# A change to a kernel

A Trainium2 kernel in Tile. Each change is traced through the code before it is run; then its result is given, and at the end why.

## The inputs

From the reference program:

~~~python
D_MODEL = 1024
BATCH = 1
SEQ = 512
DEPTH = 2
N_A_LAYERS = DEPTH // 2
N_B_LAYERS = DEPTH - N_A_LAYERS
CHUNK = 128
A_WIDTH = D_MODEL
A_GROUPS = 8
A_GROUP_DIM = A_WIDTH // A_GROUPS
HEAD_DIM = 64
N_Q_HEADS = D_MODEL // HEAD_DIM
N_KV_HEADS = 4
GQA_GROUP = N_Q_HEADS // N_KV_HEADS
WINDOW = 128
BLOCK = 128
D_FF = 2816
CONV_WIDTH = 3
PLE_DIM = 256
EPS = 1e-6
kernel_name = "yoco_gmlp_swa_sink_hybrid"
_drawn_inputs = setup_inputs
def setup_inputs(seed: int = 0) -> dict:
    key = jax.random.key(seed)
    ks = jax.random.split(key, 26)
    f32 = jnp.float32
    def nrm(k, shape, scale):
        return jax.random.normal(k, shape, f32) * scale
    def gain(k, shape):
        return 1.0 + 0.02 * jax.random.normal(k, shape, f32)
    d = D_MODEL
    return {
        "x": nrm(ks[0], (BATCH, SEQ, d), 1.0),
        "p": nrm(ks[1], (DEPTH, BATCH, SEQ, PLE_DIM), 1.0),
        "norm_mix": gain(ks[2], (DEPTH, d)),
        "norm_ffn": gain(ks[3], (DEPTH, d)),
        "norm_ple": gain(ks[4], (DEPTH, d)),
        "norm_kv": gain(ks[5], (d,)),
        "norm_final": gain(ks[6], (d,)),
        "a_w_in": nrm(ks[7], (N_A_LAYERS, d, 2 * A_WIDTH), d ** -0.5),
        "a_norm_v": gain(ks[8], (N_A_LAYERS, A_WIDTH)),
        "a_w_s": nrm(ks[9], (N_A_LAYERS, A_GROUPS, CHUNK, CHUNK), CHUNK ** -0.5),
        "a_b_s": 1.0 + nrm(ks[10], (N_A_LAYERS, A_GROUPS, CHUNK), 0.02),
        "a_w_out": nrm(ks[11], (N_A_LAYERS, A_WIDTH, d), A_WIDTH ** -0.5),
        "w_kv": nrm(ks[12], (d, 2 * N_KV_HEADS * HEAD_DIM), d ** -0.5),
        "b_w_q": nrm(ks[13], (N_B_LAYERS, d, N_Q_HEADS * HEAD_DIM), d ** -0.5),
        "b_sinks": nrm(ks[14], (N_B_LAYERS, N_Q_HEADS), 0.5),
        "b_w_o": nrm(ks[15], (N_B_LAYERS, N_Q_HEADS * HEAD_DIM, d), (N_Q_HEADS * HEAD_DIM) ** -0.5),
        "f_w_up": nrm(ks[16], (DEPTH, d, 2 * D_FF), d ** -0.5),
        "f_conv_w": nrm(ks[17], (DEPTH, CONV_WIDTH, 2 * D_FF), CONV_WIDTH ** -0.5),
        "f_conv_b": nrm(ks[18], (DEPTH, 2 * D_FF), 0.01),
        "f_w_down": nrm(ks[19], (DEPTH, D_FF, d), D_FF ** -0.5),
        "ple_w_in": nrm(ks[20], (DEPTH, PLE_DIM, d), PLE_DIM ** -0.5),
        "ple_w_gate": nrm(ks[21], (DEPTH, d, d), d ** -0.5),
        "ple_b_gate": nrm(ks[22], (DEPTH, d), 0.01),
    }
def setup_inputs(seed=0):
    import zlib
    import numpy as np
    out = dict(_drawn_inputs(seed))
    spreads = {}
    factors = {'norm_mix': 3.428,
     'norm_ffn': 3.746,
     'norm_ple': 64.0,
     'norm_kv': 8.0,
     'norm_final': 7.486,
     'a_norm_v': 7.98,
     'a_b_s': 5.419,
     'b_sinks': 22.768,
     'f_conv_b': 7.294,
     'ple_b_gate': 64.0}
    for name, (base, spread) in spreads.items():
        noise = np.random.default_rng([zlib.crc32(name.encode()), seed]).standard_normal(out[name].shape)
        drawn = base * np.exp(spread * noise) if base else spread * noise
        out[name] = __import__('jax').numpy.asarray(drawn.astype(out[name].dtype))
    for name, factor in factors.items():
        out[name] = (out[name] * factor).astype(out[name].dtype)
    return out
~~~

## The kernel

This version passes the check below.

~~~python
from contextlib import ExitStack
import concourse.bass as bass
import concourse.tile as tile
from concourse import mybir
from concourse._compat import with_exitstack
from concourse.masks import make_identity
F32 = mybir.dt.float32
F32R = mybir.dt.float32r
AF = mybir.ActivationFunctionType
ALU = mybir.AluOpType
P = 128
D = 1024
S = 512
KD = D // P
NC = S // P
FF = 2816
NJ = FF // P
PARTS = [(0, 8), (8, 15), (15, 22)]
SLOTS = 9
HEADS = 16
HD = 64
GROUPS = 4
GQ = HEADS // GROUPS
EPS = 1e-6
FAR = 1e37
FILL = {2: (1, 0), 3: (1, 1), 5: (2, 0), 7: (2, 1), 9: (3, 0), 11: (3, 1)}
VEC = {}
_at = 0
for _name, _n in [
    ("norm_mix", 2 * KD), ("norm_ffn", 2 * KD), ("norm_ple", 2 * KD), ("norm_kv", KD),
    ("norm_final", KD), ("a_norm_v", KD), ("conv_w", 2 * 3 * 2 * NJ), ("conv_b", 2 * 2 * NJ),
    ("ple_b_gate", 2 * KD),
]:
    VEC[_name] = _at
    _at += _n
NVEC = _at
UNIT = 1024
WBUFS = 4
FIRST = [(0, 2), (2, 4), (4, 8)]
@with_exitstack
def tile_yoco(ctx: ExitStack, tc: tile.TileContext, t, out: bass.AP):
    nc = tc.nc
    const = ctx.enter_context(tc.tile_pool(name="const", bufs=1))
    hp = ctx.enter_context(tc.tile_pool(name="hp", bufs=1))
    xp = ctx.enter_context(tc.tile_pool(name="xp", bufs=1))
    ap = ctx.enter_context(tc.tile_pool(name="arena", bufs=1))
    wp = ctx.enter_context(tc.tile_pool(name="wp", bufs=1))
    mp = ctx.enter_context(tc.tile_pool(name="mp", bufs=1))
    tp = ctx.enter_context(tc.tile_pool(name="tp", bufs=2))
    mmp = ctx.enter_context(tc.tile_pool(name="mmp", bufs=8, space=bass.MemoryType.PSUM))
    def psum(name):
        return mmp.tile([P, S], F32, tag="mm", name=name)
    pieces = []
    def plan(ap_, n, cols, own=None):
        if own and len(own) > 1:
            m = n // len(own)
            cuts = [(q * m, m) for q in range(len(own))]
        else:
            m = n if n <= UNIT else (n // cols + 1) // 2 * cols
            cuts = [(0, m), (m, n - m)] if m < n else [(0, n)]
        pieces.append((ap_, n, cuts, own))
    def plan_cols(w, n_chunks, kk, cols=256, k0=0):
        for c in range(n_chunks):
            plan(w[c, :, k0 * cols : (k0 + kk) * cols], kk * cols, cols)
    def plan_ffn(l):
        for i, (j0, j1) in enumerate(PARTS):
            if i == 0:
                plan_cols(t["w_up"][l], j1, KD)
            else:
                plan_cols(t["w_up"][l, j0 + 1 : j1], j1 - j0 - 1, KD)
            if i + 1 < len(PARTS):
                plan_cols(t["w_up"][l, j1 : j1 + 1], 1, KD)
            else:
                plan(t["pT"][l], 2 * S, S, own=[(mp, "m4", "m5")])
                plan_cols(t["w_pin"][l], 2, 4)
            plan_cols(t["w_down"][l], 4, j1 - j0, k0=j0)
    for k0, k1 in FIRST:
        plan(t["w_v"][0, :, k0 * 256 : k1 * 256], (k1 - k0) * 256, 256)
    plan_cols(t["w_v"][1:], 3, KD)
    plan_cols(t["w_u"], 4, KD)
    plan_cols(t["w_out"], 4, KD)
    plan_ffn(0)
    plan_cols(t["w_gate"][0], 4, KD)
    plan_cols(t["w_kv"][0:1], 1, KD)
    plan_cols(t["w_q"][0:1], 1, KD)
    plan_cols(t["w_kv"][1:2], 1, KD)
    plan_cols(t["w_q"][1:4], 3, KD)
    plan_cols(t["w_o"], 4, KD)
    plan_ffn(1)
    plan_cols(t["w_gate"][1], 2, KD)
    free = [j % SLOTS for j in range(NJ, NJ + 8)]
    for c in range(2):
        plan(t["w_gate"][1, 2 + c], 2 * UNIT, 256,
             own=[(ap, f"ah{q}", f"al{q}") for q in free[4 * c : 4 * c + 4]])
    units = [(i, q, lo, n) for i, p in enumerate(pieces) for q, (lo, n) in enumerate(p[2])]
    raws, ready = {}, {}
    state = {"raw": 0, "unit": 0, "next": 0, "tags": [0, 1, 2], "turn": 0, "pt": 0}
    def load(upto):
        while state["raw"] < min(upto, len(pieces)):
            j = state["raw"]
            a, m = pieces[j][:2]
            tags = state["tags"]
            r = wp.tile([P, 2 * UNIT], F32, tag=f"r{tags[state['turn'] % len(tags)]}", bufs=1, name=f"wraw{j}")
            state["turn"] += 1
            nc.sync.dma_start(r[:, :m], a)
            raws[j] = r
            state["raw"] += 1
    def pump(upto):
        while state["unit"] < min(upto, len(units)):
            i, q, lo, n = units[state["unit"]]
            load(i + 1)
            u = state["unit"]
            own = pieces[i][3]
            if own:
                pool, *tags = own[q]
                wh, wl = (pool.tile([P, n], F32R, tag=tg, name=f"own{u}_{tg}") for tg in tags)
            else:
                wh = wp.tile([P, UNIT], F32R, tag="wh", bufs=WBUFS, name=f"wh{u}")
                wl = wp.tile([P, UNIT], F32R, tag="wl", bufs=WBUFS, name=f"wl{u}")
            src = raws[i][:, lo : lo + n]
            nc.scalar.copy(wh[:, :n], src)
            nc.vector.tensor_sub(wl[:, :n], src, wh[:, :n].bitcast(F32))
            ready[u] = (wh, wl, n)
            state["unit"] += 1
    def take():
        u = state["next"]
        pump(u + 1)
        state["next"] += 1
        return ready.pop(u)
    def chunk(cols, kk, ahead=WBUFS):
        pump(state["next"] + ahead)
        parts = []
        while len(parts) < kk:
            wh, wl, n = take()
            parts += [(wh, wl, j * cols) for j in range(n // cols)]
        assert len(parts) == kk
        return parts
    def mm3(ps, parts, xs, c0, n=P, first=True, last=True):
        for k, ((wh, wl, off), (xh, xl)) in enumerate(zip(parts, xs)):
            a, b = off + c0, off + c0 + n
            st = first and k == 0
            en = last and k == len(parts) - 1
            nc.tensor.matmul(ps, wh[:, a:b], xh, start=st, stop=False)
            nc.tensor.matmul(ps, wh[:, a:b], xl, start=False, stop=False)
            nc.tensor.matmul(ps, wl[:, a:b], xh, start=False, stop=en)
    def mm3t(ps, xs, parts, c0, n, tok, first=True, last=True):
        for k, ((wh, wl, off), (xh, xl)) in enumerate(zip(parts, xs)):
            a, b = off + c0, off + c0 + n
            s = slice(tok * P, (tok + 1) * P)
            st = first and k == 0
            en = last and k == len(parts) - 1
            nc.tensor.matmul(ps, xh[:, s], wh[:, a:b], start=st, stop=False)
            nc.tensor.matmul(ps, xl[:, s], wh[:, a:b], start=False, stop=False)
            nc.tensor.matmul(ps, xh[:, s], wl[:, a:b], start=False, stop=en)
    vec = const.tile([P, NVEC], F32, name="vec")
    nc.sync.dma_start(vec, t["vec"])
    def v(name, i):
        c = VEC[name] + i
        return vec[:, c : c + 1]
    h = [hp.tile([P, S], F32, tag=f"h{k}", name=f"h{k}") for k in range(KD)]
    for i, (k0, k1) in enumerate(FIRST):
        load(i + 1)
        for k in range(k0, k1):
            nc.sync.dma_start(h[k], t["xT"][k])
    ones = const.tile([P, P], F32, name="ones")
    nc.vector.memset(ones, 1.0 / D)
    eps = const.tile([P, 1], F32, name="eps")
    nc.vector.memset(eps, EPS)
    def split_scaled(src, g, hi, lo):
        nc.scalar.activation(hi, src, AF.Copy, scale=g)
        nc.vector.scalar_tensor_tensor(lo, src, g, hi.bitcast(F32), op0=ALU.mult, op1=ALU.subtract)
    def split(src, hi, lo):
        nc.scalar.copy(hi, src)
        nc.vector.tensor_sub(lo, src, hi.bitcast(F32))
    def xtiles(pool, pre, tags):
        res = []
        for k in range(KD):
            hi = pool.tile([P, S], F32R, tag=f"{tags}h{k}", name=f"{pre}h{k}")
            lo = pool.tile([P, S], F32R, tag=f"{tags}l{k}", name=f"{pre}l{k}")
            res.append((hi, lo))
        return res
    class Norm:
        def __init__(self, name, gains):
            self.name = name
            self.xs = [(xtiles(pool, f"{name}{i}", tags), g) for i, (pool, tags, g) in enumerate(gains)]
            self.acc = None
        def split(self, k, i):
            xs, g = self.xs[i]
            split_scaled(h[k], g(k), *xs[k])
        def square(self, k):
            sq = tp.tile([P, S], F32, tag="sq", name=f"{self.name}sq{k}")
            nc.scalar.activation(sq, h[k], AF.Square)
            if self.acc is None:
                self.acc = sq
            else:
                acc = tp.tile([P, S], F32, tag="acc", name=f"{self.name}acc{k}")
                nc.gpsimd.tensor_add(acc, self.acc, sq)
                self.acc = acc
        def take(self, k):
            self.split(k, 0)
            self.square(k)
        def rstd(self):
            ps = psum(f"{self.name}ms")
            nc.tensor.matmul(ps, ones, self.acc, start=True, stop=True)
            std = tp.tile([P, S], F32, tag="sq", name=f"{self.name}std")
            nc.scalar.activation(std, ps, AF.Sqrt, bias=eps)
            r = tp.tile([P, S], F32, tag="rstd", name=f"{self.name}rstd")
            nc.vector.reciprocal(r, std)
            return r
        def rstd_tok(self):
            ps = psum(f"{self.name}mst")
            for c in range(NC):
                nc.tensor.matmul(ps[:, c : c + 1], self.acc[:, c * P : (c + 1) * P], ones[:, 0:1],
                                 start=True, stop=True)
            std = tp.tile([P, NC], F32, tag="stdt", bufs=1, name=f"{self.name}stdt")
            nc.scalar.activation(std, ps[:, :NC], AF.Sqrt, bias=eps)
            r = tp.tile([P, NC], F32, tag="rstdt", bufs=1, name=f"{self.name}rstdt")
            nc.vector.reciprocal(r, std)
            return r
    def slope(hd):
        return 2.0 ** (-8.0 * (hd + 1) / HEADS)
    def gain(name, l=0):
        return lambda k: v(name, l * KD + k)
    def dense_add(xs, kk, norm, take_next=True):
        for c in range(4):
            parts = chunk(256, kk)
            for j in range(2):
                m = 2 * c + j
                ps = psum(f"d{m}")
                mm3(ps, parts, xs, j * P)
                nc.vector.tensor_add(h[m], h[m], ps)
                if norm is not None:
                    norm.take(m)
    def ffn(l, norm, nxt):
        xs = norm.xs[0][0]
        rstds = []
        def up(j):
            parts = chunk(256, KD)
            cs = []
            for s in range(2):
                ps = psum(f"up{j}_{s}")
                mm3(ps, parts, xs, s * P)
                if not rstds:
                    rstds.append(norm.rstd())
                hs = tp.tile([P, S], F32, tag="hs", name=f"hs{j}_{s}")
                nc.vector.tensor_mul(hs, ps, rstds[0])
                col = s * NJ + j
                cw = [v("conv_w", (l * 3 + i) * 2 * NJ + col) for i in range(3)]
                c = tp.tile([P, S], F32, tag=f"c{s}", name=f"c{j}_{s}")
                nc.scalar.activation(c, hs, AF.Identity, bias=v("conv_b", l * 2 * NJ + col), scale=cw[2])
                nc.vector.scalar_tensor_tensor(c[:, 1:], hs[:, : S - 1], cw[1], c[:, 1:], op0=ALU.mult, op1=ALU.add)
                nc.vector.scalar_tensor_tensor(c[:, 2:], hs[:, : S - 2], cw[0], c[:, 2:], op0=ALU.mult, op1=ALU.add)
                cs.append(c)
            a = tp.tile([P, S], F32, tag="sg", name=f"a{j}")
            nc.scalar.activation(a, cs[0], AF.Silu)
            nc.vector.tensor_mul(a, a, cs[1])
            hi = ap.tile([P, S], F32R, tag=f"ah{j % SLOTS}", name=f"ah{j}")
            lo = ap.tile([P, S], F32R, tag=f"al{j % SLOTS}", name=f"al{j}")
            split(a, hi, lo)
            return hi, lo
        act = [up(0)]
        pe = None
        for i, (j0, j1) in enumerate(PARTS):
            act += [up(j) for j in range(j0 + 1, j1)]
            last = j1 == NJ
            if last:
                pe = ple_in(l)
            nact = [] if last else [up(j1)]
            dense_add(act, j1 - j0, nxt if last else None)
            act = nact
        return pe
    def ple_in(l):
        pw = chunk(S, 2)
        px = [(a[:, o : o + S], b[:, o : o + S]) for a, b, o in pw]
        pe = []
        for c in range(2):
            parts = chunk(256, 4)
            for q in range(2):
                pq = mp.tile([P, 2, S], F32, tag=f"m{2 * c + q}", name=f"pe{c}_{q}")
                for j in range(2):
                    ps = psum(f"pin{c}_{q}_{j}")
                    mm3(ps, parts[2 * q : 2 * q + 2], px, j * P)
                    nc.scalar.copy(pq[:, j, :], ps)
                    pe.append(pq[:, j, :])
        return pe
    def ple(l, norm, nxt, pe):
        xs = norm.xs[0][0]
        rstd = None
        for c in range(4):
            parts = chunk(256, KD)
            for j in range(2):
                m = 2 * c + j
                ps = psum(f"gate{m}")
                mm3(ps, parts, xs, j * P)
                if rstd is None:
                    rstd = norm.rstd()
                z = tp.tile([P, S], F32, tag="hs", name=f"z{m}")
                nc.vector.tensor_mul(z, ps, rstd)
                sg = tp.tile([P, S], F32, tag="sg", name=f"gs{m}")
                nc.scalar.activation(sg, z, AF.Sigmoid, bias=v("ple_b_gate", l * KD + m))
                nc.vector.tensor_mul(sg, sg, pe[m])
                nc.vector.tensor_add(h[m], h[m], sg)
                nxt.take(m)
    n0 = Norm("n0", [(xp, "x", gain("norm_mix", 0))])
    xs = n0.xs[0][0]
    vps = [psum(f"v0_{c}") for c in range(NC)]
    for k0, k1 in FIRST:
        parts = chunk(256, k1 - k0, ahead=1)
        for k in range(k0, k1):
            n0.split(k, 0)
        for k in range(k0, k1):
            for c in range(NC):
                mm3t(vps[c][:, :256], xs[k : k + 1], parts[k - k0 : k - k0 + 1], 0, 256, c, k == 0, k == KD - 1)
    for k in range(KD):
        n0.square(k)
    ident = const.tile([P, P], F32, name="ident")
    make_identity(nc, ident)
    far = const.tile([P, 2 * P], F32, name="far")
    nc.gpsimd.iota(far, pattern=[[1, 2 * P]], base=-P, channel_multiplier=-1,
                   allow_small_or_imprecise_dtypes=True)
    nc.gpsimd.affine_select(out=far, in_=far, pattern=[[-1, 2 * P]], compare_op=ALU.is_ge,
                            fill=-FAR, base=P, channel_multiplier=1)
    nc.gpsimd.affine_select(out=far, in_=far, pattern=[[1, 2 * P]], compare_op=ALU.is_ge,
                            fill=-FAR, base=-1, channel_multiplier=-1)
    qscale = const.tile([P, KD], F32, name="qscale")
    for hd in range(HEADS):
        nc.gpsimd.memset(qscale[hd % 2 * HD : (hd % 2 + 1) * HD, hd // 2 : hd // 2 + 1], 1.0 / (8.0 * slope(hd)))
    wsT = mp.tile([P, 8, P], F32, tag="m4", name="wsT")
    nc.scalar.dma_start(wsT, t["wsT"])
    bS = mp.tile([P, 8, P], F32, tag="m5", name="bS")
    nc.scalar.dma_start(bS.rearrange("p a b -> p (a b)"), t["b_s"].partition_broadcast(P))
    sink = const.tile([P, HEADS], F32, name="sink")
    nc.scalar.dma_start(sink, t["sinks"].partition_broadcast(P))
    nc.gpsimd.affine_select(out=wsT, in_=wsT, pattern=[[0, 8], [1, P]], compare_op=ALU.is_ge,
                            fill=0.0, base=0, channel_multiplier=-1)
    rt = n0.rstd_tok()
    zv = [mp.tile([P, D], F32, tag=f"m{c}", name=f"zv{c}") for c in range(NC)]
    ssv = const.tile([P, NC, 4], F32, name="ssv")
    rstd = None
    for q in range(4):
        if q:
            parts = chunk(256, KD)
        for c in range(NC):
            if q:
                ps = psum(f"v{q}_{c}")
                mm3t(ps[:, :256], xs, parts, 0, 256, c)
            else:
                ps = vps[c]
            z = zv[c][:, q * 256 : (q + 1) * 256]
            nc.scalar.activation(z, ps[:, :256], AF.Gelu_apprx_tanh, scale=rt[:, c : c + 1])
            sq = tp.tile([P, S], F32, tag="sq", name=f"vsq{q}_{c}")
            nc.scalar.activation(sq[:, :256], z, AF.Square, accum_out=ssv[:, c, q : q + 1])
        if q == 0:
            rstd = n0.rstd()
    rv = const.tile([P, NC], F32, name="rv")
    nc.vector.tensor_reduce(rv, ssv, axis=mybir.AxisListType.X, op=ALU.add)
    nc.scalar.activation(rv, rv, AF.Sqrt, bias=eps, scale=1.0 / D)
    nc.vector.reciprocal(rv, rv)
    for c in range(NC):
        nc.vector.tensor_scalar_mul(zv[c], zv[c], rv[:, c : c + 1])
    us = []
    for c in range(4):
        parts = chunk(256, KD)
        for j in range(2):
            m = 2 * c + j
            ps = psum(f"u{m}")
            mm3(ps, parts, xs, j * P)
            z = tp.tile([P, S], F32, tag="hs", name=f"uz{m}")
            nc.vector.tensor_mul(z, ps, rstd)
            u = tp.tile([P, S], F32, tag="sg", name=f"u{m}")
            nc.scalar.activation(u, z, AF.Gelu_apprx_tanh)
            sp = psum(f"s{m}")
            for b in range(NC):
                nc.tensor.matmul(sp[:, b * P : (b + 1) * P], zv[b][:, m * P : (m + 1) * P], wsT[:, m, :],
                                 start=True, stop=True)
            s = tp.tile([P, S], F32, tag="c0", name=f"s{m}")
            nc.vector.scalar_tensor_tensor(
                s.rearrange("p (b t) -> p b t", b=NC), sp.rearrange("p (b t) -> p b t", b=NC), v("a_norm_v", m),
                bS[:, m : m + 1, :].to_broadcast([P, NC, P]), op0=ALU.mult, op1=ALU.add)
            nc.vector.tensor_mul(u, u, s)
            hi = ap.tile([P, S], F32R, tag=f"ah{m}", name=f"ush{m}")
            lo = ap.tile([P, S], F32R, tag=f"al{m}", name=f"usl{m}")
            split(u, hi, lo)
            us.append((hi, lo))
    nf = Norm("nf0", [(xp, "x", gain("norm_ffn", 0))])
    dense_add(us, KD, nf)
    npl = Norm("np0", [(xp, "x", gain("norm_ple", 0))])
    pe = ffn(0, nf, npl)
    nm = Norm("n1", [(ap, "a", gain("norm_kv")), (xp, "x", gain("norm_mix", 1))])
    ple(0, npl, nm, pe)
    xkv, xq = nm.xs[0][0], nm.xs[1][0]
    at = ctx.enter_context(tc.tile_pool(name="at", bufs=1))
    kh = [mp.tile([P, 2, S], F32R, tag=f"m{j}", name=f"kh{j}") for j in range(2)]
    kl = [mp.tile([P, 2, S], F32R, tag=f"m{2 + j}", name=f"kl{j}") for j in range(2)]
    sides = [slice(0, HD), slice(HD, P)]
    parts = chunk(256, KD)
    kps = []
    for j in range(2):
        ps = psum(f"k{j}")
        mm3(ps, parts, xkv, j * P)
        kps.append(ps)
        for k in range(4 * j, 4 * j + 4):
            nm.split(k, 1)
    rt = nm.rstd_tok()
    rstd = nm.rstd()
    def queries(parts, g, j):
        ps = psum(f"q{g}_{j}")
        mm3(ps, parts, xq, j * P)
        qf = tp.tile([P, S], F32, tag="sq", name=f"qf{g}_{j}")
        m = 2 * g + j
        nc.vector.scalar_tensor_tensor(qf, ps, qscale[:, m : m + 1], rstd, op0=ALU.mult, op1=ALU.mult)
        qs = []
        for e in range(2):
            q = tp.tile([P, S], F32R, tag=("hs", "sg", "c0", "c1")[2 * j + e], name=f"q{g}_{j}_{e}")
            me, it = sides[e], sides[1 - e]
            nc.scalar.copy(q[me, :], qf[me, :])
            nc.vector.tensor_sub(q[it, :], qf[me, :], q[me, :].bitcast(F32))
            qs.append(q)
        return qs
    parts = chunk(256, KD)
    state["tags"] = [0, 1]
    qs = {0: queries(parts, 0, 0)}
    for j in range(2):
        kf = tp.tile([P, S], F32, tag="acc", name=f"kf{j}")
        nc.vector.tensor_mul(kf, kps[j], rstd)
        for e in range(2):
            me = sides[e]
            for side in (me, sides[1 - e]):
                nc.scalar.copy(kh[j][side, e, :], kf[me, :])
            for side in sides:
                nc.vector.tensor_sub(kl[j][side, e, :], kf[me, :], kh[j][me, e, :].bitcast(F32))
    qs[0] += queries(parts, 0, 1)
    vt = wp.tile([P, 2, NC, 256], F32R, tag="r2", bufs=1, name="vt")
    def values(parts, c):
        ps = psum(f"vv{c}")
        mm3t(ps[:, :256], xkv, parts, 0, 256, c)
        nc.scalar.activation(vt[:, 0, c, :], ps[:, :256], AF.Copy, scale=rt[:, c : c + 1])
        nc.vector.scalar_tensor_tensor(vt[:, 1, c, :], ps[:, :256], rt[:, c : c + 1], vt[:, 0, c, :].bitcast(F32),
                                       op0=ALU.mult, op1=ALU.subtract)
    o2 = [[ap.tile([P, S], F32R, tag=f"a{x}{m}", name=f"o{x}{m}") for x in "hl"] for m in range(KD)]
    steps = [(g, n) for g in range(GROUPS) for n in range(NC)]
    live = {}
    def scores(i):
        g, n = steps[i]
        k0 = 0 if n else P
        nk = 2 * P - k0
        t0 = (n - 1) * P + k0
        pr = mp.tile([P, GQ, 2 * P], F32, tag=f"m{4 + i % 2}", name=f"pr{i}")
        mx = at.tile([P, GQ], F32, tag="mx", bufs=2, name=f"mx{i}")
        for e in range(GQ):
            if e % 2 == 0:
                sc = psum(f"sc{i}_{e}")
            o = sc[:, (e % 2) * 256 : (e % 2) * 256 + nk]
            q = qs[g][e][:, n * P : (n + 1) * P]
            nc.tensor.matmul(o, q, kh[g // 2][:, g % 2, t0 : t0 + nk], start=True, stop=False)
            nc.tensor.matmul(o, q, kl[g // 2][:, g % 2, t0 : t0 + nk], start=False, stop=True)
            hd = GQ * g + e
            nc.vector.tensor_tensor_reduce(out=pr[:, e, :nk], in0=far[:, k0:], in1=o, scale=slope(hd),
                                           scalar=sink[:, hd : hd + 1], op0=ALU.add, op1=ALU.max,
                                           accum_out=mx[:, e : e + 1])
        neg = at.tile([P, GQ], F32, tag="neg", bufs=2, name=f"neg{i}")
        nc.vector.tensor_scalar_mul(neg, mx, -1.0)
        sm = at.tile([P, GQ], F32, tag="sm", bufs=2, name=f"sm{i}")
        for e in range(GQ):
            nc.scalar.activation(pr[:, e, :nk], pr[:, e, :nk], AF.Exp, bias=neg[:, e : e + 1],
                                 accum_out=sm[:, e : e + 1])
        ds = at.tile([P, GQ], F32, tag="ds", bufs=2, name=f"ds{i}")
        nc.vector.tensor_add(ds, sink[:, GQ * g : GQ * (g + 1)], neg)
        nc.scalar.activation(ds, ds, AF.Exp)
        live[i] = (pr, nk, sm, ds)
    def weights(i):
        pr, nk, sm, ds = live[i]
        nc.vector.tensor_add(ds, ds, sm)
        nc.vector.reciprocal(ds, ds)
        dg = tp.tile([P, GQ, P], F32, tag="acc", name=f"dg{i}")
        for e in range(GQ):
            nc.gpsimd.tensor_scalar_mul(dg[:, e, :], ident, ds[:, e : e + 1])
        live[i] = (pr, nk, dg)
    def turn(i):
        pr, nk, dg = live[i]
        pts = []
        for b in range(nk // P):
            tr = psum(f"tr{i}_{b}")
            for e in range(GQ):
                nc.tensor.matmul(tr[:, e * P : (e + 1) * P], pr[:, e, b * P : (b + 1) * P], dg[:, e, :],
                                 start=True, stop=True)
            q = state["pt"] = (state["pt"] + 1) % 3
            pool, tag = (ap, f"{SLOTS - 1}") if q == 2 else (at, f"{q}")
            ph = pool.tile([P, S], F32R, tag=f"ah{tag}", name=f"ph{i}_{b}")
            pl = pool.tile([P, S], F32R, tag=f"al{tag}", name=f"pl{i}_{b}")
            split(tr, ph, pl)
            pts.append((ph, pl))
        live[i] = pts
    def mix(i):
        g, n = steps[i]
        pts = live.pop(i)
        ps = psum(f"pv{i}")
        for b, (ph, pl) in enumerate(pts):
            c = n - len(pts) + 1 + b
            vh, vl = (vt[:, x, c, g * HD : (g + 1) * HD] for x in range(2))
            end = b == len(pts) - 1
            nc.tensor.matmul(ps[:HD, :], vh, ph, start=b == 0, stop=False)
            nc.tensor.matmul(ps[:HD, :], vh, pl, start=False, stop=False)
            nc.tensor.matmul(ps[:HD, :], vl, ph, start=False, stop=end)
        cols = slice(n * P, (n + 1) * P)
        for e in range(GQ):
            oh, ol = o2[2 * g + e // 2]
            src = ps[:HD, e * P : (e + 1) * P]
            nc.scalar.copy(oh[sides[e % 2], cols], src)
            nc.vector.tensor_sub(ol[sides[e % 2], cols], src, oh[sides[e % 2], cols].bitcast(F32))
    box = {}
    def fill(i):
        if i < 2:
            if i == 0:
                box["v"] = chunk(256, KD)
            for c in (2 * i, 2 * i + 1):
                values(box["v"], c)
        elif i in FILL:
            g, j = FILL[i]
            if j == 0:
                box["q"] = chunk(256, KD)
                qs[g] = []
            qs[g] += queries(box["q"], g, j)
        elif 14 <= i <= 16:
            m = i - 14
            if m % 2 == 0:
                box[m // 2] = chunk(256, KD)
            ps = psum(f"o{m}")
            mm3(ps, box[m // 2][:6], o2[:6], m % 2 * P, last=False)
            box[f"o{m}"] = ps
    last = len(steps)
    for i in range(last + 2):
        if i < last:
            scores(i)
        fill(i)
        if 0 <= i - 2:
            mix(i - 2)
        if 0 <= i - 1 < last:
            turn(i - 1)
        if i < last:
            weights(i)
    state["tags"] = [0, 1, 2]
    nf = Norm("nf1", [(xp, "x", gain("norm_ffn", 1))])
    for c in range(4):
        parts = box[c] if c in box else chunk(256, KD)
        for m in (2 * c, 2 * c + 1):
            ps = box.get(f"o{m}")
            if ps is None:
                ps = psum(f"o{m}")
                mm3(ps, parts, o2, m % 2 * P)
            else:
                mm3(ps, parts[6:], o2[6:], m % 2 * P, first=False)
            nc.vector.tensor_add(h[m], h[m], ps)
            nf.take(m)
    npl = Norm("np1", [(xp, "x", gain("norm_ple", 1))])
    pe = ffn(1, nf, npl)
    xs = npl.xs[0][0]
    parts, rstd = [], None
    N = S // 2
    for hf in range(2):
        cols = slice(hf * N, (hf + 1) * N)
        xc = [(a[:, cols], b[:, cols]) for a, b in xs]
        ms, acc = None, None
        for m in range(KD):
            if hf == 0 and m % 2 == 0:
                parts.append(chunk(256, KD))
            ps = psum(f"gate{hf}_{m}")[:, :N]
            mm3(ps, parts[m // 2], xc, m % 2 * P)
            if rstd is None:
                rstd = npl.rstd()
            z = tp.tile([P, N], F32, tag="hs", name=f"z{hf}_{m}")
            nc.vector.tensor_mul(z, ps, rstd[:, cols])
            sg = tp.tile([P, N], F32, tag="sg", name=f"gs{hf}_{m}")
            nc.scalar.activation(sg, z, AF.Sigmoid, bias=v("ple_b_gate", KD + m))
            nc.vector.tensor_mul(sg, sg, pe[m][:, cols])
            nc.vector.tensor_add(h[m][:, cols], h[m][:, cols], sg)
            sq = tp.tile([P, N], F32, tag="sq", name=f"fsq{hf}_{m}")
            nc.scalar.activation(sq, h[m][:, cols], AF.Square)
            if m == 0 or m == KD - 1:
                nacc = sq
            else:
                nacc = tp.tile([P, N], F32, tag="acc", name=f"facc{hf}_{m}")
                nc.gpsimd.tensor_add(nacc, acc, sq)
            if m == KD - 1:
                ms = psum(f"fms{hf}")[:, :N]
                nc.tensor.matmul(ms, ones, acc, start=True, stop=False)
                nc.tensor.matmul(ms, ones, nacc, start=False, stop=True)
            acc = nacc
        std = tp.tile([P, N], F32, tag="c0", name=f"fstd{hf}")
        nc.scalar.activation(std, ms, AF.Sqrt, bias=eps)
        fr = tp.tile([P, N], F32, tag="c1", name=f"frstd{hf}")
        nc.vector.reciprocal(fr, std)
        for c in range(4):
            y = wp.tile([P, 2, N], F32, tag="r0" if c % 2 else "r1", bufs=1, name=f"y{hf}_{c}")
            for j in range(2):
                m = 2 * c + j
                nc.vector.scalar_tensor_tensor(y[:, j, :], h[m][:, cols], v("norm_final", m), fr,
                                               op0=ALU.mult, op1=ALU.mult)
            (nc.sync if c % 2 else nc.scalar).dma_start(
                out[2 * c : 2 * c + 2, :, cols].rearrange("k p s -> p k s"), y)
def _layout(inputs):
    import numpy as np
    a = {k: np.asarray(x) for k, x in inputs.items()}
    def rows(w):
        return w.reshape(w.shape[0] // P, P, w.shape[1]).transpose(1, 0, 2)
    def cols(w, n=256):
        r = rows(w)
        return r.reshape(P, r.shape[1], -1, n).transpose(2, 0, 1, 3).reshape(w.shape[1] // n, P, -1)
    def per_feature(x):
        return x.reshape(-1, P).T
    o = {}
    o["xT"] = a["x"][0].T.reshape(KD, P, S)
    o["pT"] = np.stack([rows(a["p"][l, 0].T) for l in range(2)])
    o["vec"] = np.concatenate(
        [per_feature(a[n]) for n in ("norm_mix", "norm_ffn", "norm_ple", "norm_kv", "norm_final", "a_norm_v",
                                     "f_conv_w", "f_conv_b", "ple_b_gate")], axis=1)
    o["wsT"] = a["a_w_s"][0].transpose(2, 0, 1)
    o["b_s"] = a["a_b_s"][0].reshape(-1)
    o["sinks"] = a["b_sinks"][0]
    o["w_u"] = cols(a["a_w_in"][0][:, :D])
    o["w_v"] = cols(a["a_w_in"][0][:, D:])
    o["w_out"] = cols(a["a_w_out"][0])
    up = []
    for l in range(2):
        w = a["f_w_up"][l]
        g, u = (rows(x).reshape(P, KD, NJ, P) for x in (w[:, :FF], w[:, FF:]))
        up.append(np.stack([g, u], axis=3).transpose(2, 0, 1, 3, 4).reshape(NJ, P, -1))
    o["w_up"] = np.stack(up)
    o["w_down"] = np.stack([cols(a["f_w_down"][l]) for l in range(2)])
    o["w_pin"] = np.stack([cols(a["ple_w_in"][l]).reshape(2, 2, P, -1).transpose(0, 2, 1, 3).reshape(2, P, -1)
                           for l in range(2)])
    o["w_gate"] = np.stack([cols(a["ple_w_gate"][l]) for l in range(2)])
    o["w_kv"] = cols(a["w_kv"])
    o["w_q"] = cols(a["b_w_q"][0])
    o["w_o"] = cols(a["b_w_o"][0])
    return {k: np.ascontiguousarray(x) for k, x in o.items()}
def kernel(**inputs):
    import numpy as np
    import concourse.bacc as bacc
    from concourse.bass_utils import run_bass_kernel_spmd
    nc = bacc.Bacc("TRN2", target_bir_lowering=False, num_devices=1)
    arrays, args = {}, {}
    for name, a in _layout(inputs).items():
        arrays[f"in_{name}"] = a
        args[name] = nc.dram_tensor(f"in_{name}", a.shape, mybir.dt.from_np(a.dtype), kind="ExternalInput").ap()
    out = nc.dram_tensor("out_0", (KD, P, S), F32, kind="ExternalOutput").ap()
    with tile.TileContext(nc) as tc:
        tile_yoco(tc, args, out)
    r = run_bass_kernel_spmd(nc, [arrays], core_ids=[0])
    y = np.asarray(r.results[0]["out_0"])
    return np.ascontiguousarray(y.reshape(D, S).T).reshape(1, S, D)
~~~

## The check

Each version is built for the chip and then run in the instruction-level simulator with its race detector on. The run must end, and the outputs must be finite and agree with the reference within bounds. A version can fail by a data race, a semaphore race, a deadlock, NaN or inf, wrong values, a read of memory that it has not written, or a refusal by the build. The simulator fills memory that was never written with NaN and refuses most reads of bytes that still belong to an earlier tile. Tile gives a tile its slot at its first write; tiles of one tag take their slots in the order in which the code first writes them, while other ready work may be reordered; a deadlock over slots is found when the kernel is built. The race detector takes semaphore waits and drains, with what follows from them, as order. Queue order serves between TensorE's matmuls and transposes, except in the row-tile case below; on another engine it does not order a compute instruction's write after an earlier compute instruction's read, whatever the distance. It also counts as data races, when nothing orders them, two engines on one PSUM bank and 32-partition quadrant, reads included; two matmuls from different row tiles of one tiling mode into one bank and quadrant; and two Pool instructions in which different Q7 cores both read or both write the same 16 partitions, the cores being counted from each operand's start partition. A wait on an engine's compute instruction covers its earlier compute instructions. Most reads of SBUF or PSUM bytes last written under another tensor's name are refused, padding included.

## Change 1, to the kernel above

~~~diff
--- before.py
+++ after.py
@@ -36,7 +36,7 @@
 NVEC = _at
 UNIT = 1024
 WBUFS = 4
-FIRST = [(0, 2), (2, 4), (4, 8)]
+FIRST = [(0, 1), (1, 2), (2, 4), (4, 8)]
 @with_exitstack
 def tile_yoco(ctx: ExitStack, tc: tile.TileContext, t, out: bass.AP):
     nc = tc.nc
@@ -163,9 +163,13 @@
         for k in range(k0, k1):
             nc.sync.dma_start(h[k], t["xT"][k])
     ones = const.tile([P, P], F32, name="ones")
-    nc.vector.memset(ones, 1.0 / D)
-    eps = const.tile([P, 1], F32, name="eps")
-    nc.vector.memset(eps, EPS)
+    nc.vector.memset(ones, 1.0)
+    mean = const.tile([P, 1], F32, name="mean")
+    nc.vector.memset(mean, 1.0 / D)
+    minus_half = const.tile([P, NC], F32, name="minus_half")
+    nc.vector.memset(minus_half, -0.5)
+    ident = const.tile([P, P], F32, name="ident")
+    make_identity(nc, ident)
     def split_scaled(src, g, hi, lo):
         nc.scalar.activation(hi, src, AF.Copy, scale=g)
         nc.vector.scalar_tensor_tensor(lo, src, g, hi.bitcast(F32), op0=ALU.mult, op1=ALU.subtract)
@@ -199,24 +203,30 @@
         def take(self, k):
             self.split(k, 0)
             self.square(k)
+        def begin(self):
+            ps = psum(f"{self.name}ms")
+            for c in range(NC):
+                nc.tensor.matmul(ps[:, c : c + 1], self.acc[:, c * P : (c + 1) * P], mean, start=True, stop=True)
+            self.rt = inv_root(ps[:, :NC], self.name)
+            return self.rt
         def rstd(self):
-            ps = psum(f"{self.name}ms")
-            nc.tensor.matmul(ps, ones, self.acc, start=True, stop=True)
-            std = tp.tile([P, S], F32, tag="sq", name=f"{self.name}std")
-            nc.scalar.activation(std, ps, AF.Sqrt, bias=eps)
             r = tp.tile([P, S], F32, tag="rstd", name=f"{self.name}rstd")
-            nc.vector.reciprocal(r, std)
+            nc.scalar.copy(r, spread(self.rt, NC, self.name))
             return r
-        def rstd_tok(self):
-            ps = psum(f"{self.name}mst")
-            for c in range(NC):
-                nc.tensor.matmul(ps[:, c : c + 1], self.acc[:, c * P : (c + 1) * P], ones[:, 0:1],
-                                 start=True, stop=True)
-            std = tp.tile([P, NC], F32, tag="stdt", bufs=1, name=f"{self.name}stdt")
-            nc.scalar.activation(std, ps[:, :NC], AF.Sqrt, bias=eps)
-            r = tp.tile([P, NC], F32, tag="rstdt", bufs=1, name=f"{self.name}rstdt")
-            nc.vector.reciprocal(r, std)
-            return r
+    def inv_root(ms, name, scale=1.0):
+        n = ms.shape[1]
+        m = const.tile([P, n], F32, tag=f"ms{n}", bufs=2, name=f"{name}m")
+        nc.vector.tensor_scalar(m, ms, scale, EPS, op0=ALU.mult, op1=ALU.add)
+        r = const.tile([P, n], F32, tag=f"rt{n}", bufs=2, name=f"{name}rt")
+        nc.gpsimd.tensor_tensor(r, m, minus_half[:, :n], op=ALU.pow)
+        return r
+    def spread(r, n, name):
+        dg = tp.tile([P, n, P], F32, tag="acc", name=f"{name}dg")
+        ps = psum(f"{name}sp")
+        for c in range(n):
+            nc.vector.tensor_scalar_mul(dg[:, c, :], ident, r[:, c : c + 1])
+            nc.tensor.matmul(ps[:, c * P : (c + 1) * P], ones, dg[:, c, :], start=True, stop=True)
+        return ps[:, : n * P]
     def slope(hd):
         return 2.0 ** (-8.0 * (hd + 1) / HEADS)
     def gain(name, l=0):
@@ -236,14 +246,16 @@
         rstds = []
         def up(j):
             parts = chunk(256, KD)
-            cs = []
+            pss, cs = [], []
             for s in range(2):
                 ps = psum(f"up{j}_{s}")
                 mm3(ps, parts, xs, s * P)
-                if not rstds:
-                    rstds.append(norm.rstd())
+                pss.append(ps)
+                if j == 0:
+                    rstds.append((norm.begin, norm.rstd)[s]())
+            for s, ps in enumerate(pss):
                 hs = tp.tile([P, S], F32, tag="hs", name=f"hs{j}_{s}")
-                nc.vector.tensor_mul(hs, ps, rstds[0])
+                nc.vector.tensor_mul(hs, ps, rstds[1])
                 col = s * NJ + j
                 cw = [v("conv_w", (l * 3 + i) * 2 * NJ + col) for i in range(3)]
                 c = tp.tile([P, S], F32, tag=f"c{s}", name=f"c{j}_{s}")
@@ -288,14 +300,17 @@
         rstd = None
         for c in range(4):
             parts = chunk(256, KD)
+            pss = []
+            for j in range(2):
+                ps = psum(f"gate{c}_{j}")
+                mm3(ps, parts, xs, j * P)
+                pss.append(ps)
+                if c == 0:
+                    rstd = (norm.begin, norm.rstd)[j]()
             for j in range(2):
                 m = 2 * c + j
-                ps = psum(f"gate{m}")
-                mm3(ps, parts, xs, j * P)
-                if rstd is None:
-                    rstd = norm.rstd()
                 z = tp.tile([P, S], F32, tag="hs", name=f"z{m}")
-                nc.vector.tensor_mul(z, ps, rstd)
+                nc.vector.tensor_mul(z, pss[j], rstd)
                 sg = tp.tile([P, S], F32, tag="sg", name=f"gs{m}")
                 nc.scalar.activation(sg, z, AF.Sigmoid, bias=v("ple_b_gate", l * KD + m))
                 nc.vector.tensor_mul(sg, sg, pe[m])
@@ -313,8 +328,17 @@
                 mm3t(vps[c][:, :256], xs[k : k + 1], parts[k - k0 : k - k0 + 1], 0, 256, c, k == 0, k == KD - 1)
     for k in range(KD):
         n0.square(k)
-    ident = const.tile([P, P], F32, name="ident")
-    make_identity(nc, ident)
+    def gate_values(q):
+        parts = chunk(256, KD)
+        res = []
+        for c in range(NC):
+            if c % 2 == 0:
+                ps = psum(f"v{q}_{c}")
+            res.append(ps[:, c % 2 * 256 : c % 2 * 256 + 256])
+            mm3t(res[c], xs, parts, 0, 256, c)
+        return res
+    vps = {0: [ps[:, :256] for ps in vps], 1: gate_values(1)}
+    rt = n0.begin()
     far = const.tile([P, 2 * P], F32, name="far")
     nc.gpsimd.iota(far, pattern=[[1, 2 * P]], base=-P, channel_multiplier=-1,
                    allow_small_or_imprecise_dtypes=True)
@@ -326,36 +350,28 @@
     for hd in range(HEADS):
         nc.gpsimd.memset(qscale[hd % 2 * HD : (hd % 2 + 1) * HD, hd // 2 : hd // 2 + 1], 1.0 / (8.0 * slope(hd)))
     wsT = mp.tile([P, 8, P], F32, tag="m4", name="wsT")
-    nc.scalar.dma_start(wsT, t["wsT"])
+    nc.sync.dma_start(wsT, t["wsT"])
     bS = mp.tile([P, 8, P], F32, tag="m5", name="bS")
-    nc.scalar.dma_start(bS.rearrange("p a b -> p (a b)"), t["b_s"].partition_broadcast(P))
+    nc.sync.dma_start(bS.rearrange("p a b -> p (a b)"), t["b_s"].partition_broadcast(P))
     sink = const.tile([P, HEADS], F32, name="sink")
-    nc.scalar.dma_start(sink, t["sinks"].partition_broadcast(P))
+    nc.sync.dma_start(sink, t["sinks"].partition_broadcast(P))
     nc.gpsimd.affine_select(out=wsT, in_=wsT, pattern=[[0, 8], [1, P]], compare_op=ALU.is_ge,
                             fill=0.0, base=0, channel_multiplier=-1)
-    rt = n0.rstd_tok()
     zv = [mp.tile([P, D], F32, tag=f"m{c}", name=f"zv{c}") for c in range(NC)]
     ssv = const.tile([P, NC, 4], F32, name="ssv")
-    rstd = None
     for q in range(4):
-        if q:
-            parts = chunk(256, KD)
+        if q >= 2:
+            vps[q] = gate_values(q)
         for c in range(NC):
-            if q:
-                ps = psum(f"v{q}_{c}")
-                mm3t(ps[:, :256], xs, parts, 0, 256, c)
-            else:
-                ps = vps[c]
             z = zv[c][:, q * 256 : (q + 1) * 256]
-            nc.scalar.activation(z, ps[:, :256], AF.Gelu_apprx_tanh, scale=rt[:, c : c + 1])
+            nc.scalar.activation(z, vps[q][c], AF.Gelu_apprx_tanh, scale=rt[:, c : c + 1])
             sq = tp.tile([P, S], F32, tag="sq", name=f"vsq{q}_{c}")
             nc.scalar.activation(sq[:, :256], z, AF.Square, accum_out=ssv[:, c, q : q + 1])
-        if q == 0:
+        if q == 2:
             rstd = n0.rstd()
-    rv = const.tile([P, NC], F32, name="rv")
-    nc.vector.tensor_reduce(rv, ssv, axis=mybir.AxisListType.X, op=ALU.add)
-    nc.scalar.activation(rv, rv, AF.Sqrt, bias=eps, scale=1.0 / D)
-    nc.vector.reciprocal(rv, rv)
+    sv = const.tile([P, NC], F32, name="sv")
+    nc.vector.tensor_reduce(sv, ssv, axis=mybir.AxisListType.X, op=ALU.add)
+    rv = inv_root(sv, "v", 1.0 / D)
     for c in range(NC):
         nc.vector.tensor_scalar_mul(zv[c], zv[c], rv[:, c : c + 1])
     us = []
@@ -401,7 +417,8 @@
         kps.append(ps)
         for k in range(4 * j, 4 * j + 4):
             nm.split(k, 1)
-    rt = nm.rstd_tok()
+        if j == 0:
+            rt = nm.begin()
     rstd = nm.rstd()
     def queries(parts, g, j):
         ps = psum(f"q{g}_{j}")
@@ -419,7 +436,7 @@
         return qs
     parts = chunk(256, KD)
     state["tags"] = [0, 1]
-    qs = {0: queries(parts, 0, 0)}
+    qs = {0: []}
     for j in range(2):
         kf = tp.tile([P, S], F32, tag="acc", name=f"kf{j}")
         nc.vector.tensor_mul(kf, kps[j], rstd)
@@ -427,9 +444,9 @@
             me = sides[e]
             for side in (me, sides[1 - e]):
                 nc.scalar.copy(kh[j][side, e, :], kf[me, :])
-            for side in sides:
-                nc.vector.tensor_sub(kl[j][side, e, :], kf[me, :], kh[j][me, e, :].bitcast(F32))
-    qs[0] += queries(parts, 0, 1)
+            for side, eng in ((me, nc.vector), (sides[1 - e], nc.gpsimd)):
+                eng.tensor_sub(kl[j][side, e, :], kf[me, :], kh[j][me, e, :].bitcast(F32))
+        qs[0] += queries(parts, 0, j)
     vt = wp.tile([P, 2, NC, 256], F32R, tag="r2", bufs=1, name="vt")
     def values(parts, c):
         ps = psum(f"vv{c}")
@@ -555,49 +572,69 @@
     npl = Norm("np1", [(xp, "x", gain("norm_ple", 1))])
     pe = ffn(1, nf, npl)
     xs = npl.xs[0][0]
-    parts, rstd = [], None
     N = S // 2
-    for hf in range(2):
-        cols = slice(hf * N, (hf + 1) * N)
-        xc = [(a[:, cols], b[:, cols]) for a, b in xs]
-        ms, acc = None, None
-        for m in range(KD):
-            if hf == 0 and m % 2 == 0:
-                parts.append(chunk(256, KD))
-            ps = psum(f"gate{hf}_{m}")[:, :N]
-            mm3(ps, parts[m // 2], xc, m % 2 * P)
-            if rstd is None:
-                rstd = npl.rstd()
+    half = [slice(hf * N, (hf + 1) * N) for hf in range(2)]
+    parts, acc, last_sq, root = [], {}, {}, {}
+    def gate(hf, c):
+        if hf == 0:
+            parts.append(chunk(256, KD))
+        pss = []
+        for j in range(2):
+            ps = psum(f"gate{hf}_{c}_{j}")[:, :N]
+            mm3(ps, parts[c], [(a[:, half[hf]], b[:, half[hf]]) for a, b in xs], j * P)
+            pss.append(ps)
+        return pss
+    def gated(hf, c, pss):
+        for m, ps in zip((2 * c, 2 * c + 1), pss):
             z = tp.tile([P, N], F32, tag="hs", name=f"z{hf}_{m}")
-            nc.vector.tensor_mul(z, ps, rstd[:, cols])
+            nc.vector.tensor_mul(z, ps, rstd[:, half[hf]])
             sg = tp.tile([P, N], F32, tag="sg", name=f"gs{hf}_{m}")
             nc.scalar.activation(sg, z, AF.Sigmoid, bias=v("ple_b_gate", KD + m))
-            nc.vector.tensor_mul(sg, sg, pe[m][:, cols])
-            nc.vector.tensor_add(h[m][:, cols], h[m][:, cols], sg)
+            nc.vector.tensor_mul(sg, sg, pe[m][:, half[hf]])
+            hm = h[m][:, half[hf]]
+            nc.vector.tensor_add(hm, hm, sg)
             sq = tp.tile([P, N], F32, tag="sq", name=f"fsq{hf}_{m}")
-            nc.scalar.activation(sq, h[m][:, cols], AF.Square)
-            if m == 0 or m == KD - 1:
-                nacc = sq
+            nc.scalar.activation(sq, hm, AF.Square)
+            if m == KD - 1:
+                last_sq[hf] = sq
+            elif m == 0:
+                acc[hf] = sq
             else:
-                nacc = tp.tile([P, N], F32, tag="acc", name=f"facc{hf}_{m}")
-                nc.gpsimd.tensor_add(nacc, acc, sq)
-            if m == KD - 1:
-                ms = psum(f"fms{hf}")[:, :N]
-                nc.tensor.matmul(ms, ones, acc, start=True, stop=False)
-                nc.tensor.matmul(ms, ones, nacc, start=False, stop=True)
-            acc = nacc
-        std = tp.tile([P, N], F32, tag="c0", name=f"fstd{hf}")
-        nc.scalar.activation(std, ms, AF.Sqrt, bias=eps)
-        fr = tp.tile([P, N], F32, tag="c1", name=f"frstd{hf}")
-        nc.vector.reciprocal(fr, std)
+                a = tp.tile([P, N], F32, tag="c0", name=f"facc{hf}_{m}")
+                nc.gpsimd.tensor_add(a, acc[hf], sq)
+                acc[hf] = a
+    def final_root(hf):
+        ps = psum(f"fms{hf}")
+        for c in range(N // P):
+            for i, a in enumerate((acc[hf], last_sq[hf])):
+                nc.tensor.matmul(ps[:, c : c + 1], a[:, c * P : (c + 1) * P], mean, start=i == 0, stop=i == 1)
+        root[hf] = inv_root(ps[:, : N // P], f"fin{hf}")
+    def final(hf):
+        r = spread(root[hf], N // P, f"fin{hf}")
         for c in range(4):
-            y = wp.tile([P, 2, N], F32, tag="r0" if c % 2 else "r1", bufs=1, name=f"y{hf}_{c}")
+            y = (mp if c == 3 else wp).tile([P, 2, N], F32, tag="m4" if c == 3 else f"r{c}", bufs=1, name=f"y{hf}_{c}")
             for j in range(2):
                 m = 2 * c + j
-                nc.vector.scalar_tensor_tensor(y[:, j, :], h[m][:, cols], v("norm_final", m), fr,
+                nc.vector.scalar_tensor_tensor(y[:, j, :], h[m][:, half[hf]], v("norm_final", m), r,
                                                op0=ALU.mult, op1=ALU.mult)
             (nc.sync if c % 2 else nc.scalar).dma_start(
-                out[2 * c : 2 * c + 2, :, cols].rearrange("k p s -> p k s"), y)
+                out[2 * c : 2 * c + 2, :, half[hf]].rearrange("k p s -> p k s"), y)
+    held = gate(0, 0)
+    npl.begin()
+    pss = gate(0, 1)
+    rstd = npl.rstd()
+    gated(0, 0, held)
+    gated(0, 1, pss)
+    for c in (2, 3):
+        gated(0, c, gate(0, c))
+    for c in range(4):
+        gated(1, c, gate(1, c))
+        if c == 0:
+            final_root(0)
+        if c == 1:
+            final(0)
+    final_root(1)
+    final(1)
 def _layout(inputs):
     import numpy as np
     a = {k: np.asarray(x) for k, x in inputs.items()}
~~~

### Trace

1. Hunks in diff order.
   - `FIRST` gets four pieces.
   - `ones` becomes 1.0. `mean`, `minus_half` and an earlier `ident` are added in `const`, and `eps` goes.
   - `Norm.begin`, `rstd`, `inv_root` and `spread` replace the Sqrt path. New tags are `ms4`, `rt4`, `ms2`, `rt2`, and `dg` joins tag `acc`.
   - `ffn.up` and `ple` do both matmul groups before the elementwise work.
   - `gate_values` packs two value groups per bank.
   - Three DMAs move to the sync queue.
   - `rv` comes from `inv_root`.
   - In attention, `begin` runs at j == 0, queries move into the key loop, and half the `kl` subtractions go to Pool.
   - The tail is rewritten: `facc` uses tag `c0`, and `y` uses `r0`, `r1`, `r2` and `m4`.

2. `FIRST`. The pieces are 256, 256, 512 and 1024 columns, each at most `UNIT`, so each is one unit and `chunk(256, k1 - k0, ahead=1)` gets 1, 1, 2 and 4 parts. The assert holds. Does `load(4)` deadlock? Tags go r0, r1, r2, r0, so `wraw3` wants `wraw0`'s slot before the code has written `wraw0`'s readers. Those readers are the copy and subtraction of unit 0. They need only `wraw0`'s DMA and a fresh `wh`/`wl` slot, with four buffers each. They are ready and may be scheduled past the blocked DMA, after which r0 frees. The `h[4..7]` loads are independent too. No cycle exists.

3. `begin`. `ps[:, c : c + 1]` with stationary `acc` [128 x 128 tokens] and moving `mean` [128, 1] gives sum/1024 per token. Four starts in one bank hit four disjoint columns, each complete in one matmul. The PSUM page says a start clears bits and not data, so earlier columns survive.

4. `inv_root`. `m = ms * scale + EPS` on Vector takes one PSUM input. Then `nc.gpsimd.tensor_tensor(r, m, minus_half[:, :n], op=ALU.pow)` reads SBUF only, so the ban on PSUM for Pool is respected. The Trainium skill does not say whether Pool takes `pow` as a two-tensor operation; the printed lines show no conflict. The value is (mean+EPS)^-0.5 with a positive base, hence finite. `sv` has shape [P, 4], so n is 4; the tail has n = 2.

5. `rt4` has two buffers. The order is n0, v, nf0, np0, n1, nf1, np1. nf0 takes n0's slot after the gelus and n0's spread. np1 takes n1's after `values`, which ends at i = 1. Each last read precedes the reuse in code.

6. `spread`. `out[i, t] = sum_k 1.0 * dg[k, t]`, and `dg` is diagonal, so every partition gets r[t]. Does `dg` under tag `acc` collide with a live accumulator? `begin` is always coded before `rstd` and is the last read of `self.acc`. The next norm's accumulators come later. `ones` has no other reader that wants 1/D: the old `ms` matmuls are gone, and `final_root` uses `mean`.

7. `ffn.up`, j = 0: s = 0 appends rt, s = 1 appends the rstd tile, and `rstds[1]` is used. For j = 1 nothing is appended. In `ple`, c = 0 calls `begin` then `rstd`, and `nxt.take` comes after. Held banks are two gates plus `ms` and `sp`, below eight.

8. Value phase. Four `v0` banks, two for q = 1, and `n0ms` make seven. q = 2 takes one free bank, and the other waits for a q = 0 gelu, which needs only `rt`. The two groups in a bank run one after the other on TensorE, at columns 0-255 and 256-511. The second start clears bits after the first group has ended, and queue order serves between them. Gelu reads are coded after both groups, and same-bank accesses across engines are serialised. `rstd` is bound at q == 2, before `us`.

9. Moved DMAs. `wsT` and `bS` still take m4 and m5 first, and `affine_select` follows the `wsT` DMA as a tracked dependency. Sync issues plain and broadcast loads as well as Scalar does.

10. Attention. `qs[0]` gets j = 0 then j = 1, the same list order. `kf` uses `acc` after n1's `dg`. The Vector part writes `kl[j][me]`; the Pool part writes the other side. Inputs `kf[me]` and `kh[j][me]` start on the same partition, all in SBUF.

11. Can the Pool halves race between cores? For e = 0, cores 0-3 read 0-63 and write 64-127; for e = 1 they read 64-127 and write 0-63. Different cores handle 64-127 in full-width Pool work such as `dg`. For these `kl` halves no other Pool instruction writes the same bytes. The `kf` slot's earlier Pool writer is ordered through the Vector write of `kf`, and its later user waits for the tile release. If the detector counts partitions irrespective of tensor, `kl[1]` against `dg0` would be suspect, for nothing in the data makes the first weights wait on `kl[1]`. The `qscale` memset at partition 64 beside the full-width `far` selects has that same pattern in the version that passes, with no data dependency between them. This stays the residual doubt.

12. Tail slots. Tag `sq` has two buffers. `fsq0_7` lives until `final_root(0)`, coded after `gated(1, 0)`. `fsq1_0` holds the other slot as `acc[1]`, so `fsq1_1` waits for `fsq0_7`. Does `final_root(0)` depend on `fsq1_1`? It reads `facc0_6` and `fsq0_7`, and its bank follows `gate1_0_*` banks that the `z` multiplications have already freed. So it can be scheduled first, the slot frees, and no cycle forms. Tag `c0`: `facc0_6` and `facc1_1` fit in two, and `facc1_2` is coded after the root.

13. `final_root`: for each column, start at i = 0 and accumulate at i = 1, before the next column's start. Accumulators 0-6 plus the last square cover all eight. `final` reads `r` as the only PSUM input of each operation. `y` in r0-r2 follows the split raw tiles; m4 follows the last `pT` reads. `pe` sits in m0-m3, untouched.

14. Space. h 16, xp 32, arena 36, wp 56, mp 24, tp 28 and `at` 8 KiB make 204800 bytes. `const` is about 4320 with 32-byte padding, and small `at` tiles are 256. The total is 209376, below about 212,800. `eps`, `stdt` and `rstdt` are gone.

15. Weighing: slot waits at `wraw3` and `fsq1_1` resolve by reordering, and the arithmetic holds. The riskiest new access is the Pool subtraction into the opposite half. The forecast is a pass, with a Pool-core race and a refusal of `pow` as the remaining risks.

Verdict before the run: it passes the check (chance of passing: 71 in 100).

### Result

The version passed the check.

## Why change 1 passed

A near version deadlocked:

~~~text
DeadlockException: Deadlock detected!
Tile n0ms_414 (needed by I-415, InstMatmult from kernel.py::209) is waiting for a slot of tag 'mm' of pool 'mmp' (bufs=8); all of that tag's slots are held by v0_0_132, v0_1_133, v0_2_134, v0_3_135, v1_0_314, v1_1_339, v1_2_364, v1_3_389.
Tile wraw10_934 (needed by I-935, InstDMACopy from kernel.py::105) is waiting for a slot of tag 'r1' of pool 'wp' (bufs=1); all of that tag's slots are held by wraw7_618.
Tile wraw11_1026 (needed by I-1027, InstDMACopy from kernel.py::105) is waiting for a slot of tag 'r2' of pool 'wp' (bufs=1); all of that tag's slots are held by wraw8_750.
[cut]
~~~

From that version to this one:

~~~diff
--- before.py
+++ after.py
@@ -329,9 +329,14 @@
     for k in range(KD):
         n0.square(k)
-    parts = chunk(256, KD)
-    for c in range(NC):
-        ps = psum(f"v1_{c}")
-        mm3t(ps[:, :256], xs, parts, 0, 256, c)
-        vps.append(ps)
+    def gate_values(q):
+        parts = chunk(256, KD)
+        res = []
+        for c in range(NC):
+            if c % 2 == 0:
+                ps = psum(f"v{q}_{c}")
+            res.append(ps[:, c % 2 * 256 : c % 2 * 256 + 256])
+            mm3t(res[c], xs, parts, 0, 256, c)
+        return res
+    vps = {0: [ps[:, :256] for ps in vps], 1: gate_values(1)}
     rt = n0.begin()
     far = const.tile([P, 2 * P], F32, name="far")
@@ -357,13 +362,8 @@
     for q in range(4):
         if q >= 2:
-            parts = chunk(256, KD)
+            vps[q] = gate_values(q)
         for c in range(NC):
-            if q >= 2:
-                ps = psum(f"v{q}_{c}")
-                mm3t(ps[:, :256], xs, parts, 0, 256, c)
-            else:
-                ps = vps[NC * q + c]
             z = zv[c][:, q * 256 : (q + 1) * 256]
-            nc.scalar.activation(z, ps[:, :256], AF.Gelu_apprx_tanh, scale=rt[:, c : c + 1])
+            nc.scalar.activation(z, vps[q][c], AF.Gelu_apprx_tanh, scale=rt[:, c : c + 1])
             sq = tp.tile([P, S], F32, tag="sq", name=f"vsq{q}_{c}")
             nc.scalar.activation(sq[:, :256], z, AF.Square, accum_out=ssv[:, c, q : q + 1])
~~~

The easiest place to break is the bank budget before `rt = n0.begin()`. Pool `mmp` has `bufs=8`, and every value bank stays held until a gelu with `scale=rt[:, c : c + 1]` reads it. That scale comes from the tile `n0ms`, which `begin` itself must place in the same tag.

The near version gave each of the four `v1` groups its own bank. Its message lists the result: `v0_0` to `v0_3` and `v1_0` to `v1_3` hold all eight slots, and `n0ms_414` waits. The gelus that would free a bank wait for `rt`, so the cycle closes. The blocked `wraw10` and `wraw11` loads are likely downstream of it.

Here `if c % 2 == 0:` calls `psum` only twice per `gate_values`, so four plus two banks are held and `n0ms` is the seventh. Its reader in `inv_root` needs no gelu, so that bank comes free before any gelu runs.

Sharing a bank is sound. The second group's start clears only bits, as the PSUM page states, and comes after the first group has ended. The groups use columns 0-255 and 256-511. The slot rule comes from the message and the code.

On a chip. No chip run of this version is shown, and a pass in the simulator leaves that open.

The trace in hindsight. Step 8 decided it: its count of four, two and one bank is right, and it closes the risk the near version met. Step 15 instead named the Pool subtraction as the riskiest access.

Step 8 is false where "the other waits for a q = 0 gelu": `n0ms` is read only by `inv_root`'s `tensor_scalar`, so its bank is free before any gelu, and q = 2 can take it as its second bank.

Step 4 left Pool `pow` open; the pass shows the build and simulator accept it. Step 11 left the wide reading as a doubt; no Pool race was reported. The reordering claimed in steps 2 and 12 is consistent with a build that found no deadlock. Step 14's total recounts to 209376.

To carry over. When a change issues matmul groups before the statistic that scales them, count the PSUM slots held until that statistic exists, and include the slot that the statistic's own matmul needs.
